# A change to a kernel

A Trainium2 kernel in raw Bass. Each change is traced through the code before it is run; then its result is given, and at the end why.

## The inputs

From the reference program:

~~~python
D_MODEL = 1024
BATCH = 1
SEQ = 256
DEPTH = 1
HEAD_DIM = 64
DSA_GROUPS = ((128, 1), (512, 4), (2048, 16))
DSA_HEADS_PER_GROUP = 4
DSA_HEADS = DSA_HEADS_PER_GROUP * len(DSA_GROUPS)
MOBA_HEADS = 8
MOBA_BLOCK = 256
MOBA_TOPK = 3
MOBA_Q_CHUNK = 64
D_FF = ((8 * D_MODEL // 3 + 127) // 128) * 128
DSA_WIDTH = DSA_HEADS * HEAD_DIM
MOBA_WIDTH = MOBA_HEADS * HEAD_DIM
DSA_OUT = DSA_HEADS_PER_GROUP * HEAD_DIM
IN_WIDTH = 3 * DSA_WIDTH + 3 * MOBA_WIDTH + 2 * D_MODEL
EPS = 1e-6
NEG = -1e30
f32 = jnp.float32
DEPTH_2 = 2
N_Q_A = 16
N_KV_A = 2
GROUP_A = N_Q_A // N_KV_A
WINDOW = 128
BLOCK = 128
N_H_B = 16
ROT_DIM = HEAD_DIM // 4
ROPE_THETA = 500000.0
D_FF_2 = -(-8 * D_MODEL // (3 * 256)) * 256
N_MIXERS = 2
N_A = (DEPTH_2 + 1) // 2
N_B = DEPTH_2 // 2
QKV_A = (N_Q_A + 2 * N_KV_A) * HEAD_DIM
QKV_B = 3 * N_H_B * HEAD_DIM
_drawn_inputs = setup_inputs
def setup_inputs(seed=0):
    out = dict(first_inputs(seed))
    for name, value in second_inputs(seed + 1).items():
        if name != "x":
            out[name + "_2"] = value
    return out
def setup_inputs(seed=0):
    import zlib
    import numpy as np
    out = dict(_drawn_inputs(seed))
    spreads = {}
    factors = {'norm_ffn1': 5.695,
     'norm_mix': 6.612,
     'norm_ffn2': 7.26,
     'norm_final': 2.768,
     'ada_b_2': 3.764,
     'norm1_g_2': 4.204,
     'q_norm_a_2': 8.0,
     'k_norm_a_2': 8.0,
     'sinks_a_2': 32.297,
     'norm2_g_2': 6.08}
    for name, (base, spread) in spreads.items():
        noise = np.random.default_rng([zlib.crc32(name.encode()), seed]).standard_normal(out[name].shape)
        drawn = base * np.exp(spread * noise) if base else spread * noise
        out[name] = __import__('jax').numpy.asarray(drawn.astype(out[name].dtype))
    for name, factor in factors.items():
        out[name] = (out[name] * factor).astype(out[name].dtype)
    return out
~~~

## The kernel

This version passes the check below. Parts that the changes do not touch are left out, as marked.

~~~python
from contextlib import ExitStack
import numpy as np
import concourse.bass as bass
from concourse import mybir
P = 128
S = 256
D = 1024
KD = D // P
FF = 2816
KF = FF // P
HD = 64
EPS = 1e-6
# ... lines 13 to 26 left out
TURNS = 3
# ... lines 28 to 62 left out
MIX3_OUTS = [(w, i) for i in range(KD) for w in ("k3", "v3", "q3")]
# ... lines 64 to 80 left out
LAST = {o: i for i, (o, k) in enumerate(TILES)}
# ... lines 82 to 105 left out
for _name, _n in (("g_ffn1", 8), ("g_mix", 8), ("g_ffn2", 8), ("g_fin", 8), ("n1", 16), ("n2", 16), ("adab", 96),
                  ("gq", 1), ("gqp", 1), ("gk", 1), ("gkp", 1), ("sink", 16)):
    VEC[_name] = (sum(n for _, n in VEC.values()), _n)
NVEC = sum(n for _, n in VEC.values())
CON = {}
for _name, _n in (("ident", P), ("ones", P), ("perm", P), ("tri", P), ("dmask", 3 * P), ("mask2", S), ("blk", 2),
                  ("invf", 1), ("dist", 4 * S)):
    CON[_name] = (sum(n for _, n in CON.values()), _n)
NCON = sum(n for _, n in CON.values())
def constants():
# ... lines 116 to 120 left out
    put("ident", i == j)
    put("ones", np.ones((P, P)))
# ... lines 123 to 128 left out
    put("tri", i > j)
# ... lines 130 to 177 left out
def two_blocks(nc: bass.Bass, x_in, stream, ada, con_in, c_in, pos_in, out):
    with ExitStack() as ctx:
        def sb(name, shape, dt=F32, scope=ctx):
            return scope.enter_context(nc.sbuf_tensor(name, shape, dt))
# ... lines 182 to 208 left out
        ps = ctx.enter_context(nc.psum_tensor("ps", [P, 8, 512], F32))
# ... lines 210 to 238 left out
        with ExitStack() as scope:
# ... lines 240 to 244 left out
            qt2 = sb("qt2", [P, TURNS, 4, S], F32, scope)
            s2 = sb("s2", [P, 4, 2, 2 + 3 * P], F32, scope)
            pT2 = sb("pT2", [P, 2, 2, 3 * P], F32, scope)
# ... lines 248 to 252 left out
            stk = sb("stk", [P, 32], F32, scope)
            nsink = sb("nsink", [P, 16], F32, scope)
            dgk = sb("dgk", [P, 2, S], F32, scope)
        with ExitStack() as scope:
            k3 = sb("k3", [P, 2, 2, S], F32, scope)
            q3 = sb("q3", [P, 2, 2, S], F32, scope)
            vt3 = sb("vt3", [P, 2, 2, S], F32, scope)
# ... lines 260 to 266 stand in the diff
        raw_in = [sem(f"raw_in{i}") for i in range(RAW)]
        first_in = [sem(f"first_in{i}") for i in range(2)]
        x_part = [sem(f"x_part{i}") for i in range(len(X_PARTS) - 1)]
        cond_in, pos_in_sem, ident_in, con_rest, stored = (sem(n) for n in ("cond_in", "pos_in", "ident_in", "con_rest", "stored"))
        hi_done, lo_done, gemm, ada_done = (sem(n) for n in ("hi_done", "lo_done", "gemm", "ada_done"))
        h_hi, h_lo, x_new, sq_done, ss_done = (sem(n) for n in ("h_hi", "h_lo", "x_new", "sq_done", "ss_done"))
        rs_sum, rs_var, rs_exp, rb_done, rf_exp, rf_done, rt_sum, rt_done, t_done = (
# ... lines 274 to 284 left out
        nsink_ok, sink2, s2_done, low2, exp2, norm2, t2_done, pT2_ok, pv2_done, o2_hi, o2_lo = (
            sem(n) for n in ("nsink_ok", "sink2", "s2_done", "low2", "exp2", "norm2", "t2_done", "pT2_ok", "pv2_done", "o2_hi", "o2_lo"))
        plain3, shifted3, vT3_done, v3_ok, z3_done, zm3, ln3, sp3, zr_hi, zr_lo, c3_done, d3, exp3, pv3_done, o3_hi, o3_lo, tri_ok = (
            sem(n) for n in ("plain3", "shifted3", "vT3_done", "v3_ok", "z3_done", "zm3", "ln3", "sp3", "zr_hi", "zr_lo", "c3_done", "d3", "exp3",
                             "pv3_done", "o3_hi", "o3_lo", "tri_ok"))
# ... lines 290 to 295 left out
        def k(name, i=0, n=None):
            n = CON[name][1] if n is None else n
            return con[:, CON[name][0] + i:CON[name][0] + i + n]
# ... lines 299 to 382 left out
        def _(e):
            at = [0]
            def tiles(upto, begin, operand):
                while at[0] < upto:
# ... lines 387 to 393 left out
                    if o[0] in PAIRED:
                        wh, wl = (ring(w, c, j * P, (j + 2) * P) for w in (whi, wlo))
                        for tt in range(2):
                            b, x_hi, x_lo = bank[:, tt * S:tt * S + S], r_hi[:, tt * P:tt * P + P], r_lo[:, tt * P:tt * P + P]
                            e.matmul(b, x_hi, wh, start=kt == 0 and tt == 0, stop=False, skip_group_check=True)
                            if j == 0 and tt == 0:
                                e.wait_ge(lo_done, c + 2)
                            e.matmul(b, x_hi, wl, start=False, stop=False, skip_group_check=True)
                            mm = e.matmul(b, x_lo, wh, start=False, stop=kt == KD - 1, skip_group_check=True)
                        at[0] = i + 2
                    else:
                        wh, wl = (ring(w, c, j * P, (j + 1) * P) for w in (whi, wlo))
                        shared = o[0] in ("wo2", "wo3") and o[1] % 2 == 1
                        e.matmul(bank, wh, r_hi, start=i == FIRST[o] and not shared, stop=False, skip_group_check=True)
                        e.matmul(bank, wh, r_lo, start=False, stop=False, skip_group_check=True)
                        if j == 0 or i == CH // 2 and c == 0:
                            e.wait_ge(lo_done, c + 2 if i else 1)
                        mm = e.matmul(bank, wl, r_hi, start=False, stop=i == LAST[o], skip_group_check=True)
                        at[0] = i + 1
                    if at[0] - 1 in MARKS:
                        mm.then_inc(gemm, 1)
# ... lines 415 to 425 left out
            def sums(s):
# ... lines 427 to 430 left out
                for i in range(n):
                    mm = e.matmul(bank[:, i * S:(i + 1) * S], k("ones"), ss[i][:], start=True, stop=True, skip_group_check=True)
                mm.then_inc(rs_sum, 1)
                e.wait_ge(rs_sum, s + 1)
            def root_columns():
                e.wait_ge(rb_done, 2)
                for tt in range(2):
                    mm = e.matmul(ps[:, 7, tt:tt + 1], Rb[:, tt * P:(tt + 1) * P], k("ident", 0, 1), start=True, stop=True, skip_group_check=True)
                mm.then_inc(rt_sum, 1)
# ... lines 440 to 485 left out
            def turn(dst, src, n):
                for j in range(n):
                    mm = e.transpose(dst[:, j * P:(j + 1) * P], src(j), k("ident"))
                return mm
            def times_values(pT, value, first, last):
                bank = ps[:, 7, :]
                for tt, cols in enumerate((slice(0, S), slice(P, S))):
                    for hh in range(2):
                        mm = e.matmul(bank[HD * hh:HD * hh + HD, cols], value(tt, hh), pT(hh)[:, S * tt:S + P * tt],
                                      start=first and tt == 0, stop=last and tt == 1, skip_group_check=True)
                return mm
            def mix1():
# ... lines 498 to 511 left out
                def upto(tick, tile=0):
                    tiles(c0 + tick * CH + tile, begin, operand)
                def scores(q, jp, hh):
                    half = slice(HD * hh, HD * hh + HD)
                    e.wait_ge(scaled1, SCALED1[("qa", 4 + jp)])
                    if q:
                        e.wait_ge(low1, 2 * q)
                    for tt in range(2):
                        for g in range(3):
                            i = 2 * g + jp
                            dst = ps[:, 3, g * P:(g + 1) * P] if tt == 0 else ps[:, 4 + g // 2, g % 2 * S:g % 2 * S + S]
                            mm = e.matmul(dst, q1[half, i, P * tt:P * tt + P], k1[half, i, 0:P + P * tt], start=True, stop=True,
                                          skip_group_check=True)
                    mm.then_inc(s1_done, 1)
                def pair_scores(p):
# ... lines 527 to 529 left out
                    for part in range(2):
                        for hh in range(2):
                            half = slice(HD * hh, HD * hh + HD)
                            mm = e.matmul(ps[:, 3 + hh, P * part:P + 2 * P * part], q1[half, i, P * part:P * part + P], k1[half, i, 0:P + P * part],
                                          start=True, stop=True, skip_group_check=True)
                    mm.then_inc(s1_done, 1)
                def keys_first(n, src):
                    if n:
                        e.wait_ge(pT1_ok, n)
                    turn(ps[:, 6, :], lambda j: src[:, j * P:(j + 1) * P], 3).then_inc(t1_done, 1)
                def outputs(no, i, turned, first, last):
                    e.wait_ge(pT1_ok, turned)
                    times_values(lambda hh: pT1[:, hh, :], lambda tt, hh: v1[:, tt, i * P + HD * hh:i * P + HD * hh + HD], first,
                                 last).then_inc(pv1_done, 1)
                def turns(jp, tick):
                    upto(tick)
# ... lines 546 to 549 left out
                    for g in range(3):
                        for hh in range(2):
                            u = 2 * g + hh
                            upto(tick + u // 4, u % 4 * 2)
                            if g and hh == 0:
                                outputs(3 * jp + g - 1, 2 * g - 2 + jp, 6 * jp + u, g == 1, False)
                            keys_first(6 * jp + u, sA[:, hh, g, :])
                    upto(tick + 1, 4)
                    outputs(3 * jp + 2, 4 + jp, 6 * jp + 6, False, True)
                upto(0, SUM_AT[1])
                sums(1)
                upto(5)
                root_columns()
                for q, (tick, jp, hh) in enumerate(SETS):
                    upto(tick)
                    scores(q, jp, hh)
                    if hh == 1:
                        turns(jp, tick + 3)
                for tick, p in PAIRS:
                    upto(tick)
                    pair_scores(p)
                    if p:
                        pair_turns(p - 1, upto, keys_first, outputs, tick, 3)
                pair_turns(3, upto, keys_first, outputs, 39, 6)
                upto(46)
            def pair_turns(p, upto, keys_first, outputs, tick, tile):
                upto(tick, tile)
# ... lines 577 to 579 left out
                for hh in range(2):
                    upto(tick, tile + 2 * hh)
                    keys_first(12 + 2 * p + hh, sA[:, hh, p % 2, :])
                upto(tick, tile + 4)
                outputs(6 + p, 6 + p, 12 + 2 * p + 2, True, True)
# ... lines 585 to 629 left out
            def mix2():
# ... lines 631 to 646 left out
                products = heads_product(3, o2hi, o2lo, o2_hi, o2_lo, free)
                def upto(tick, tile=0):
                    tiles(c0 + min(tick * CH + tile, 10 * CH), begin, operand)
                    if tick >= 10:
                        tiles(c0 + tick * CH + tile, *products)
                def turn_queries(n, w1, w2):
                    e.wait_ge(shifted2, 1 + 2 * n + 2 if n else 2)
                    if n == 2:
                        e.wait_ge(kT2_ok, 1)
                    elif n:
                        e.wait_ge(du2, n)
                    bank = ps[:, 2, :]
                    e.matmul(bank[:, 0:S], k("perm"), w1, start=True, stop=True, skip_group_check=True)
                    for tt in range(2):
                        mm = e.matmul(bank[:, S + 2 * tt:S + 2 * tt + 2], w2[:, tt * P:(tt + 1) * P], k("blk"), start=True, stop=True,
                                      skip_group_check=True)
                    mm.then_inc(x2_done, 1)
                def key_roots():
                    e.wait_ge(dgk_ok, 1)
                    e.wait_ge(du2, 2)
                    for hh in range(2):
                        mm = e.matmul(ps[HD * hh:HD * hh + HD, 2, 0:S], k("ones", 0, HD), dgk[:, hh, :], start=True, stop=True,
                                      skip_group_check=True)
                    mm.then_inc(kb2_done, 1)
                def scores(i):
                    e.wait_ge(f2, i + 2)
                    if i == 0:
                        e.wait_ge(kT2_ok, 1)
                        e.wait_ge(plain2, 5)
                    else:
                        e.wait_ge(low2, 4 * i)
                    for part in range(2):
                        for hh in range(2):
                            half = slice(HD * hh, HD * hh + HD)
# ... lines 681 to 695 stand in the diff
                        e.wait_ge(o2_lo, i)
                    else:
                        e.wait_ge(v2_ok, 1)
                    times_values(lambda hh: pT2[:, i % 2, hh, :], lambda tt, hh: v2[:, tt, HD * hh:HD * hh + HD], True, True).then_inc(pv2_done, 1)
                upto(0, SUM_AT[3])
                sums(3)
                upto(4)
                turn_queries(0, kt2[:, 1, :], kt2[:, 2, :])
                upto(4, 2)
                e.wait_ge(shifted2, 3)
# ... lines 706 to 728 stand in the diff
                operand = normed(5, S + 2)
                def begin(o, new):
                    n = MIX3_OUTS.index(o)
                    if new and n < 3:
                        e.wait_ge(x_new, 4 * KD + n + 1)
                    if new and n >= 5:
                        e.wait_ge(plain3, {5: 2, 6: 0, 7: 1}.get(n, n - 3) + 1)
                    return ps[:, mix3_bank(o), 0:S + 2]
                def free(m):
                    if m < 6:
# ... lines 739 to 744 stand in the diff
                    if tick >= 24:
# ... lines 746 to 754 stand in the diff
                    if i:
                        e.wait_ge(zm3, 2 * i)
                    for part in range(2):
                        for hh in range(2):
                            half = slice(HD * hh, HD * hh + HD)
                            mm = e.matmul(ps[:, 3 + hh, S * part:S + P * part], k3[half, b, 1, P * part:P * part + P], q3[half, b, 1, P * part:S],
                                          start=True, stop=True, skip_group_check=True)
                    mm.then_inc(z3_done, 1)
                def behind(i):
                    for hh in range(2):
                        n, c = 2 * (i % 2) + hh, ps[:, 5 + hh, :]
                        e.wait_ge(zr_lo, 2 * i + hh + 1)
                        if i == 0 and hh == 0:
                            e.wait_ge(tri_ok, 1)
                            e.wait_ge(plain3, 5)
# ... lines 770 to 797 stand in the diff
                mm = e.matmul(ps[:, 7, 0:S], Rb[:, 0:P], Rb[:], start=True, stop=True, skip_group_check=True)
            mm.then_inc(warmed, 1)
            ffn(0)
            down(0)
            mix1()
            up()
            wout()
# ... lines 805 to 813 left out
        def _(e):
            at = [1]
            def lo(upto):
                while at[0] < len(SEQ) and (SEQ[at[0]][0] == "a" or SEQ[at[0]][1] <= upto):
# ... lines 818 to 847 left out
            def rows_anew(s, part):
                e.wait_ge(rb_done, s + 1)
                a, b = part * KD // 2, (part + 1) * KD // 2
# ... lines 851 to 986 left out
            def rope_angles():
# ... lines 988 to 1003 left out
                for part in (c1, c2, c3):
                    then(e.scalar_tensor_tensor(b, c, -part, b, ALU.mult, ALU.add))
# ... lines 1006 to 1015 left out
            def mix1():
# ... lines 1017 to 1076 left out
                def heads_lo(n):
                    e.wait_ge(y1_hi, n + 1)
                    e.tensor_tensor(y1lo[:, n, :], ps[:, 7, 0:S], y1hi[:, n, :].bitcast(F32), ALU.subtract).then_inc(y1_lo, 1)
# ... lines 1080 to 1083 left out
                for t in range(46):
# ... lines 1085 to 1094 left out
                    for q, (tick, jp, hh) in enumerate(SETS):
# ... lines 1096 to 1099 left out
                        if hh and t == tick + 5:
                            heads_lo(jp)
                    for tick, p in PAIRS:
                        if t == tick + 3:
                            heads_lo(2 + p)
# ... lines 1105 to 1144 left out
            def mix2():
                c0 = C0["mix2"]
                e.tensor_scalar(nsink[:], v("sink", 0, 16), -1.0, None, ALU.mult).then_inc(nsink_ok, 1)
                def plain(o, dst, bias):
# ... lines 1149 to 1153 left out
                    e.tensor_tensor(dst, bank[:, 0:S], Rb[:], ALU.mult).then_inc(plain2, 1)
# ... lines 1155 to 1164 left out
                def key_roots():
                    e.wait_ge(r2_ok, 1)
                    for hh in range(2):
                        for tt in range(2):
                            g = e.tensor_scalar(dgk[:, hh, tt * P:(tt + 1) * P], k("ident"), stk[:, 2 * tt + hh:2 * tt + hh + 1], None, ALU.mult)
                    g.then_inc(dgk_ok, 1)
# ... lines 1171 to 1174 left out
                def softened(i):
# ... lines 1176 to 1179 left out
                    for hh in range(2):
                        for tt in range(2):
                            s = s2[:, b, hh, (1 if tt == 0 else 2 + P):(1 + P if tt == 0 else 2 + 3 * P)]
# ... lines 1183 to 1185 left out
                def normed(i):
# ... lines 1187 to 1190 left out
                    for hh in range(2):
                        e.wait_ge(v_step.sem, v_step.n - 1 + hh)
                        for tt in range(2):
                            s = s2[:, b, hh, (1 if tt == 0 else 2 + P):(1 + P if tt == 0 else 2 + 3 * P)]
                            t = e.tensor_scalar(s, s, mx2[:, b, hh, 4 + tt:5 + tt], None, ALU.mult)
                    t.then_inc(norm2, 1)
                def heads_lo(i):
                    e.wait_ge(o2_hi, i + 1)
                    e.tensor_tensor(o2lo[:, i, :], ps[:, 7, 0:S], o2hi[:, i, :].bitcast(F32), ALU.subtract).then_inc(o2_lo, 1)
                for t in range(1, 18):
# ... lines 1201 to 1215 left out
                    if t == 4:
                        roots(0, stk, None)
                        key_roots()
                    if 0 <= t - 7 < KD:
                        normed(t - 7)
                    if t - 10 in WO2_AT:
                        residuals(3, WO2_AT[t - 10], c0 + t + 3)
# ... lines 1223 to 1233 stand in the diff
                    if t == 12:
                        modulate(1)
                    if t == 14:
                        shift_lo(1)
                for ms in ((2, 3), (4, 5), (6, 7)):
                    residuals(3, ms, c0 + 20)
                lo(c0 + 21)
            def mix3():
                c0 = C0["mix3"]
                def plain(o):
# ... lines 1244 to 1249 left out
                    if i > 1:
                        if w[0] == "v":
                            e.wait_ge(vT3_done, i - 1)
# ... lines 1253 to 1256 left out
                    e.tensor_tensor((k3, q3, vt3)[j][:, b, 0, :], bank[:, 0:S], Rb[:], ALU.mult).then_inc(plain3, 1)
                def masked(i):
# ... lines 1259 to 1261 left out
                    for hh in range(2):
                        e.tensor_tensor(z3[:, 2 * (i % 2) + hh, 0, :], ps[:, 3 + hh, 0:3 * P], k("dmask"), ALU.add).then_inc(zm3, 1)
                def softplus(i):
                    for hh in range(2):
                        z = z3[:, 2 * (i % 2) + hh]
                        e.wait_ge(ln3, 2 * i + hh + 1)
                        e.scalar_tensor_tensor(z[:, 2, :], z[:, 0, :], 0.0, z[:, 1, :], ALU.max, ALU.add).then_inc(sp3, 1)
                    for hh in range(2):
                        z = z3[:, 2 * (i % 2) + hh]
                        v_step.mark(e.scalar_tensor_tensor(z[:, 3, :], z[:, 0, :], 0.0, z[:, 1, :], ALU.min, ALU.subtract))
                def low_part(i):
                    for hh in range(2):
                        n = 2 * (i % 2) + hh
                        e.wait_ge(zr_hi, 2 * i + hh + 1)
                        e.tensor_tensor(zr3[:, n, 1, :], z3[:, n, 2, :], zr3[:, n, 0, :].bitcast(F32), ALU.subtract).then_inc(zr_lo, 1)
                def logs(i):
                    for hh in range(2):
                        z = z3[:, 2 * (i % 2) + hh]
                        e.wait_ge(c3_done, 2 * i + hh + 1)
                        e.tensor_tensor(z[:, 1, :], z[:, 3, :], ps[:, 5 + hh, 0:3 * P], ALU.subtract).then_inc(d3, 1)
                def heads_lo(i):
                    e.wait_ge(o3_hi, i + 1)
                    e.tensor_tensor(o3lo[:, i, :], ps[:, 7, 0:S], o3hi[:, i, :].bitcast(F32), ALU.subtract).then_inc(o3_lo, 1)
                for t in range(1, 32):
                    i, phase = divmod(t - 1, 3)
# ... lines 1287 to 1289 left out
                    if t == 3:
                        for w in ("k3", "v3", "q3"):
                            plain((w, 0))
                    elif t > 3 and i < KD:
                        plain((("k3", "v3", "q3")[phase], i))
                    if t - 24 in WO2_AT:
                        residuals(5, WO2_AT[t - 24], c0 + t + 3)
                    if phase == 1 and 0 < i <= KD:
# ... lines 1298 to 1311 stand in the diff
                        shift_lo(3)
                for ms in ((2, 3), (4, 5), (6, 7)):
                    residuals(5, ms, c0 + 34)
                lo(c0 + 35)
            e.memset(Rb[:], 0.0).then_inc(zeroed, 1)
            v_step.mark(e.memset(shift[:], 0.0))
            e.wait_ge(x_part[0], 16)
# ... lines 1319 to 1338 left out
        def _(e):
            at = [1]
            def hi(upto):
                while at[0] < len(SEQ) and (SEQ[at[0]][0] == "a" or SEQ[at[0]][1] <= upto):
# ... lines 1343 to 1345 left out
                    if kind == "w":
# ... lines 1347 to 1349 left out
                        e.activation(ring(whi, n), raw[:, s % RAW, :], ACT.Copy).then_inc(hi_done, 1)
            def first_hi(i):
# ... lines 1352 to 1354 left out
                e.activation(ring(whi, 0)[:, a], raw[:, 0, a], ACT.Copy).then_inc(hi_done, 1)
            def exp_ln_table():
                e.add_instruction(mybir.InstLoadActFuncSet(name=nc.get_next_instruction_name(), act_func_set_id=EXP_LN_SET))
            def operand_hi(s, m):
# ... lines 1359 to 1362 left out
                e.activation(hhi[:, m, 0:S], x[:, m, :], ACT.Copy, scale=gain(s, m)).then_inc(h_hi, 1)
            def rows_hi(s, c, per, part):
                for m in range(part * KD // 2, (part + 1) * KD // 2):
# ... lines 1366 to 1368 left out
            def squares(s, m):
                for i in range(SQUARES[s]):
                    if m >= 3:
                        e.wait_ge(ss_done, sum_no(s, m - 2, i))
                    dst = ss[i][:] if m == 0 else sq[i][:, m % 2, :]
                    e.activation(dst, x[:, m, :], ACT.Square, scale=v("g_fin", m) if i else 1.0).then_inc(sq_done, 1)
# ... lines 1375 to 1391 left out
            def shift_hi(j):
# ... lines 1393 to 1395 left out
                e.activation(hhi[:, :, S:S + 2], shift[:, layer, half, :, :], ACT.Copy).then_inc(sh_hi, 1)
# ... lines 1397 to 1405 left out
            def hidden_hi(n, f):
                e.wait_ge(hid_f, n * KF + f + 1)
                e.activation(hidhi[:, f, :], hidf[:, f % 3, :], ACT.Copy).then_inc(hid_hi, 1)
# ... lines 1409 to 1452 left out
            def mix1():
                c0 = C0["mix1"]
                def values(i, o):
                    e.wait_ge(gemm, END[o])
                    if i == 0:
                        e.wait_ge(rt_done, 1)
                    bank = ps[:, mix1_bank(o), :]
                    for tt in range(2):
                        t = e.activation(v1[:, tt, i * P:(i + 2) * P], bank[:, tt * S:tt * S + S], ACT.Copy, scale=rtok[:, tt:tt + 1])
                    t.then_inc(valued1, 1)
                def exps(q, hh):
                    s, mx = sA[:, hh], st1[:, hh, :]
                    for tt in range(2):
                        e.wait_ge(low1, 2 * q + tt + 1)
                        e.activation(s[:, :, tokens(tt)], s[:, :, tokens(tt)], ACT.Exp, bias=mx[:, 4 + tt:5 + tt], scale=-1.0,
                                     accum_out=mx[:, 6 + tt:7 + tt]).then_inc(exp1, 1)
# ... lines 1469 to 1474 left out
                def turned(n):
                    e.wait_ge(t1_done, n + 1)
                    if n > 1:
                        e.wait_ge(pv1_done, n // 2)
                    e.activation(pT1[:, n % 2, :], ps[:, 6, 0:3 * P], ACT.Copy).then_inc(pT1_ok, 1)
                def heads_hi(n, product):
                    e.wait_ge(pv1_done, product)
                    e.activation(y1hi[:, n, :], ps[:, 7, 0:S], ACT.Copy).then_inc(y1_hi, 1)
                for t in range(46):
                    if t == 2:
                        estimate(1)
                    if t in (8, 10, 12):
                        values(t - 8, ("va", t - 8))
                    if t == 21:
                        values(6, ("vb", 0))
                    if t == 27:
                        values(8, ("vb", 2))
                    for q, (tick, jp, hh) in enumerate(SETS):
                        if hh and t == tick + 3:
                            for n in range(4):
                                turned(6 * jp + n)
                        if hh and t == tick + 4:
                            for n in range(4, 6):
                                turned(6 * jp + n)
                            heads_hi(jp, 3 * jp + 3)
                    hi(c0 + t + 4)
                    for q, (tick, jp, hh) in enumerate(SETS):
                        if t == tick:
                            exps(q, hh)
                    for tick, p in PAIRS:
                        if t == tick + 2:
                            turned(12 + 2 * p)
                            turned(12 + 2 * p + 1)
                    for tick, p in PAIRS:
                        if t == tick:
                            pair_exps(p)
                        if t == tick + 2:
                            heads_hi(2 + p, 6 + p + 1)
# ... lines 1513 to 1517 left out
            def up():
                c0 = C0["up"]
                def merged_hi(m):
                    e.wait_ge(mg_sum, m + 1)
                    e.activation(mghi[:, m, :], mg[:, m % 2, 0, :], ACT.Copy).then_inc(mg_hi, 1)
# ... lines 1523 to 1543 left out
            def mix2():
# ... lines 1545 to 1553 left out
                    e.wait_ge(a_step.sem, a_step.n)
                    e.activation(st[:, 8:12], st[:, 4:8], ACT.Exp, scale=-0.5).then_inc(exp2r, 1)
                def exps(i):
                    b = i % 4
                    for hh in range(2):
                        for tt in range(2):
                            e.wait_ge(low2, 4 * i + 2 * hh + tt + 1)
# ... lines 1561 to 1571 stand in the diff
                for t in range(1, 18):
                    if t == 2:
                        estimate(3)
                    if t == 12:
                        closing_estimate()
                    if t == 3:
                        shifted(1, kt2[:, 1, :], kt2[:, 2, :], kt2[:, 0, :], stk[:, 30:31])
                        shifted(2, vt2[:, 1, :], None, vt2[:, 0, :], stk[:, 31:32])
                    if 0 <= t - 3 < KD:
                        i = t - 3
                        if i >= TURNS:
                            e.wait_ge(f2, i - TURNS + 2)
                        shifted(i + 3, qt2[:, i % TURNS, 0, :], qt2[:, i % TURNS, 1, :], q2[:, i, :], st2[:, i, 30:31])
                    if t == 4:
                        estimate_roots(0, stk)
                        e.wait_ge(vT2_done, 1)
                        e.activation(v2[:], ps[:, 6, 0:S].rearrange("p (t f) -> p t f", t=2), ACT.Copy).then_inc(v2_ok, 1)
# ... lines 1589 to 1602 stand in the diff
                        operands(4, WO2_AT[t - 10])
                for ms in ((2, 3), (4, 5), (6, 7)):
                    operands(4, ms)
# ... lines 1606 to 1612 stand in the diff
                    e.wait_ge(plain3, MIX3_OUTS.index((w, i)) + 1)
                    e.activation(buf[:, b, 1, :], buf[:, b, 0, :], ACT.Identity, bias=st3[:, b, j:j + 1],
                                 scale=HD ** -0.5 if w[0] == "q" else 1.0).then_inc(shifted3, 1)
                def log_terms(i):
                    for hh in range(2):
                        z = z3[:, 2 * (i % 2) + hh]
                        e.wait_ge(zm3, 2 * i + hh + 1)
# ... lines 1620 to 1624 left out
                def high_part(i):
                    for hh in range(2):
                        n = 2 * (i % 2) + hh
                        e.wait_ge(sp3, 2 * i + hh + 1)
                        e.activation(zr3[:, n, 0, :], z3[:, n, 2, :], ACT.Copy).then_inc(zr_hi, 1)
                def exps(i):
                    for hh in range(2):
# ... lines 1632 to 1637 stand in the diff
                for t in range(1, 32):
                    i, phase = divmod(t - 1, 3)
                    if t == 2:
                        estimate(5)
                    if t == 3:
                        for w in ("k3", "v3", "q3"):
                            shifted(w, 0)
                    elif t > 3 and i < KD:
                        shifted(("k3", "v3", "q3")[phase], i)
                    if phase == 1:
# ... lines 1648 to 1663 stand in the diff
                        operands(6, WO2_AT[t - 24])
                for ms in ((2, 3), (4, 5), (6, 7)):
                    operands(6, ms)
                hi(c0 + 36)
            exp_ln_table()
            operand_hi(0, 0)
            first_hi(0)
# ... lines 1671 to 1697 left out
        def _(e):
# ... lines 1699 to 1723 left out
                    e.wait_ge(rope_ok, 1)
                e.tensor_tensor(w3, w1, rope[:, cos, :], ALU.mult).then_inc(cos2, 1)
            def rotated(n, w0, w3, w4):
                e.wait_ge(cos2, n + 1)
                e.wait_ge(du2, n + 1)
                e.tensor_tensor(w0, w3, w4, ALU.add).then_inc(f2, 1)
# ... lines 1730 to 1736 stand in the diff
                z.then_inc(sink2, 1)
            sums(0, range(1, KD))
            sums(1, range(1, KD))
            biases()
            sums(2, range(1, KD))
            sums(3, range(1, KD))
            for i in range(4):
# ... lines 1744 to 1746 left out
            for i in range(KD):
                w = qt2[:, i % TURNS]
# ... lines 1749 to 1757 left out
def layout(inputs):
# ... lines 1759 to 1771 left out
    w["q3"], w["k3"], w["v3"] = (a["wqkv_b_2"][0][:, i * D:(i + 1) * D] for i in range(3))
# ... lines 1773 to 1808 left out
~~~

## The check

Each version is built for the chip and then run in the instruction-level simulator with its race detector on. The run must end, and the outputs must be finite and agree with the reference within bounds. A version can fail by a data race, a semaphore race, a deadlock, NaN or inf, wrong values, a read of memory that it has not written, or a refusal by the build. The simulator fills memory that was never written with NaN and refuses most reads of bytes that still belong to an earlier tile.

## Change 1, to the kernel above

~~~diff
--- before.py
+++ after.py
@@ -260,7 +260,7 @@
             v3 = sb("v3", [P, 2, 2, P], F32, scope)
             z3 = sb("z3", [P, 4, 4, 3 * P], F32, scope)
             zr3 = sb("zr3", [P, 4, 2, 3 * P], F32R, scope)
-            trir = sb("trir", [P, P], F32R, scope)
+            trir = sb("trir", [P, 2, P], F32R, scope)
             o3hi = sb("o3hi", [P, KD, S], F32R, scope)
             o3lo = sb("o3lo", [P, KD, S], F32R, scope)
             st3 = sb("st3", [P, 2, 4], F32, scope)
@@ -681,15 +681,19 @@
                             mm = e.matmul(ps[:, 3 + hh, P * part:P + 2 * P * part], q2[half, i, P * part:P * part + P], kT2[half, 0:P + P * part],
                                           start=True, stop=True, skip_group_check=True)
                     mm.then_inc(s2_done, 1)
-                def keys_first(i, hh):
+                def keys_first(i):
                     e.wait_ge(norm2, i + 1)
-                    n = 2 * i + hh
-                    if n:
-                        e.wait_ge(pT2_ok, n)
+                    if i:
+                        e.wait_ge(pT2_ok, 2 * i)
                     else:
                         e.wait_ge(plain2, 6)
-                    s = s2[:, i % 4, hh, :]
-                    turn(ps[:, 6, :], lambda j: s[:, (1, 2 + P, 2 + 2 * P)[j]:(1, 2 + P, 2 + 2 * P)[j] + P], 3).then_inc(t2_done, 1)
+                    if i:
+                        e.wait_ge(o2_lo, i)
+                    for j in range(6):
+                        dst = ps[:, 6, j * P:(j + 1) * P] if j < 4 else ps[:, 7, (j - 2) * P:(j - 1) * P]
+                        o = (1, 2 + P, 2 + 2 * P)[j % 3]
+                        mm = e.transpose(dst, s2[:, i % 4, j // 3, o:o + P], k("ident"))
+                    mm.then_inc(t2_done, 1)
                 def outputs(i):
                     e.wait_ge(pT2_ok, 2 * i + 2)
                     if i:
@@ -706,23 +710,21 @@
                 turn(ps[:, 6, :], lambda j: vt2[:, 1, j * P:(j + 1) * P], 2).then_inc(vT2_done, 1)
                 upto(4, 6)
                 turn_queries(1, qt2[:, 0, 0, :], qt2[:, 0, 1, :])
-                for t in range(5, 16):
-                    if 0 <= t - 6 < KD:
-                        upto(t)
+                upto(5, 2)
+                key_roots()
+                upto(5, 4)
+                turn_queries(2, qt2[:, 1, 0, :], qt2[:, 1, 1, :])
+                for t in range(6, 16):
+                    upto(t, 1)
+                    if t - 6 < KD:
                         scores(t - 6)
-                    if t == 5:
-                        upto(t, 2)
-                        key_roots()
-                    if 0 <= t - 8 < KD:
-                        upto(t, 3)
+                    if t > 7:
                         outputs(t - 8)
-                    if 0 < t - 4 < KD:
-                        upto(t, 4)
+                    upto(t, 4)
+                    if t - 4 < KD:
                         turn_queries(t - 3, qt2[:, (t - 4) % TURNS, 0, :], qt2[:, (t - 4) % TURNS, 1, :])
-                    for hh in range(2):
-                        if 0 <= t - 7 < KD:
-                            upto(t, 5 + 2 * hh)
-                            keys_first(t - 7, hh)
+                    if 0 <= t - 7 < KD:
+                        keys_first(t - 7)
                 upto(18)
             def mix3():
                 c0 = C0["mix3"] * CH
@@ -739,6 +741,7 @@
                         e.wait_ge(plain3, 22 + m // 2)
                     else:
                         e.wait_ge(zm3, 16)
+                        e.wait_ge(v3_ok, KD)
                 products = heads_product(5, o3hi, o3lo, o3_hi, o3_lo, free)
                 def upto(tick, tile=0):
                     tiles(c0 + min(tick * CH + tile, 24 * CH), begin, operand)
@@ -746,9 +749,12 @@
                         tiles(c0 + tick * CH + tile, *products)
                 def turn_values(i):
                     e.wait_ge(shifted3, 3 * i + 2)
-                    if i > 1:
-                        e.wait_ge(o3_lo, i - 1)
-                    turn(ps[:, 7, :], lambda j: vt3[:, i % 2, 1, j * P:(j + 1) * P], 2).then_inc(vT3_done, 1)
+                    if i:
+                        e.wait_ge(zm3, 2 * i)
+                        e.wait_ge(v3_ok, i)
+                    for j in range(2):
+                        mm = e.transpose(ps[:, 3 + j, 3 * P:4 * P], vt3[:, i % 2, 1, j * P:(j + 1) * P], k("ident"))
+                    mm.then_inc(vT3_done, 1)
                 def scores(i):
                     b = i % 2
                     e.wait_ge(shifted3, 3 * i + 3)
@@ -770,28 +776,32 @@
                         if i:
                             e.wait_ge(d3, 2 * i - 1 + hh)
                         for part in range(2):
-                            e.matmul(c[:, 0:3 * P], trir[:], zr3[:, n, part, :], start=part == 0, stop=False, skip_group_check=True)
-                        e.matmul(c[:, P:S], k("ones"), z3[:, n, 2, S:3 * P], start=False, stop=True, skip_group_check=True).then_inc(c3_done, 1)
+                            e.matmul(c[:, 0:3 * P], trir[:, 0, :], zr3[:, n, part, :], start=part == 0, stop=False, skip_group_check=True)
+                        for part in range(2):
+                            mm = e.matmul(c[:, P:S], trir[:, 1, :], zr3[:, n, part, S:3 * P], start=False, stop=part == 1, skip_group_check=True)
+                        mm.then_inc(c3_done, 1)
                 def outputs(i):
                     e.wait_ge(exp3, 2 * i + 2)
-                    e.wait_ge(v3_ok, min(i + 2, KD))
+                    e.wait_ge(v3_ok, i + 1)
+                    if i:
+                        e.wait_ge(o3_lo, i)
                     times_values(lambda hh: z3[:, 2 * (i % 2) + hh, 1, :], lambda tt, hh: v3[:, i % 2, tt, HD * hh:HD * hh + HD], True,
                                  True).then_inc(pv3_done, 1)
                 upto(0, SUM_AT[5])
                 sums(5)
-                for i in range(KD + 2):
-                    if 0 < i <= KD:
-                        upto(3 * i + 1)
-                        scores(i - 1)
+                for i in range(1, KD + 1):
+                    upto(3 * i + 1)
+                    if i > 2:
+                        outputs(i - 3)
                     if i > 1:
-                        upto(3 * i + 2, 2)
-                        outputs(i - 2)
-                    if 0 < i <= KD:
-                        upto(3 * i + 3, 6)
-                        behind(i - 1)
-                    if i < KD:
-                        upto(3 * i + 3, 7)
-                        turn_values(i)
+                        behind(i - 2)
+                    turn_values(i - 1)
+                    scores(i - 1)
+                upto(27, 6)
+                outputs(KD - 2)
+                behind(KD - 1)
+                upto(29, 2)
+                outputs(KD - 1)
                 upto(32)
             e.wait_ge(zeroed, 1)
             for _ in range(WARM):
@@ -1223,11 +1233,11 @@
                     lo(c0 + t + 3)
                     if 0 <= t - 6 < KD:
                         softened(t - 6)
+                    if 0 <= t - 8 < KD:
+                        heads_lo(t - 8)
                     if 0 <= t - 4 < KD:
                         i = t - 4
                         partner(i + 1, qt2[:, i % TURNS, 3, :], 1, st2[:, i, :])
-                    if 0 <= t - 8 < KD:
-                        heads_lo(t - 8)
                     if 0 <= t - 4 < KD:
                         i = t - 4
                         roots(i + 1, st2[:, i, :], -(HD ** -0.5))
@@ -1298,14 +1308,18 @@
                         softplus(i - 1)
                     lo(c0 + t + 3)
                     if phase == 0 and 0 < i <= KD:
+                        if i > 2:
+                            heads_lo(i - 3)
+                        if i > 1:
+                            logs(i - 2)
                         masked(i - 1)
-                    if phase == 1:
-                        if 0 < i <= KD:
-                            low_part(i - 1)
-                        if i > 1:
-                            heads_lo(i - 2)
-                    if phase == 2 and 0 < i <= KD:
-                        logs(i - 1)
+                    if phase == 1 and 0 < i <= KD:
+                        low_part(i - 1)
+                    if t == 27:
+                        heads_lo(KD - 2)
+                        logs(KD - 1)
+                    if t == 29:
+                        heads_lo(KD - 1)
                     if t == 25:
                         modulate(3)
                     if t == 27:
@@ -1561,11 +1575,13 @@
                             s = s2[:, b, hh, (0 if tt == 0 else 1 + P):(1 + P if tt == 0 else 2 + 3 * P)]
                             e.activation(s, s, ACT.Exp, bias=mx2[:, b, hh, tt:tt + 1], scale=-1.0,
                                          accum_out=mx2[:, b, hh, 2 + tt:3 + tt]).then_inc(exp2, 1)
-                def turned(i, hh):
-                    e.wait_ge(t2_done, 2 * i + hh + 1)
+                def turned(i):
+                    e.wait_ge(t2_done, i + 1)
                     if i > 1:
                         e.wait_ge(pv2_done, i - 1)
-                    e.activation(pT2[:, i % 2, hh, :], ps[:, 6, 0:3 * P], ACT.Copy).then_inc(pT2_ok, 1)
+                    both = pT2[:, i % 2].rearrange("p h c -> p (h c)")
+                    e.activation(both[:, 0:4 * P], ps[:, 6, :], ACT.Copy).then_inc(pT2_ok, 1)
+                    e.activation(both[:, 4 * P:6 * P], ps[:, 7, S:2 * S], ACT.Copy).then_inc(pT2_ok, 1)
                 def heads_hi(i):
                     e.wait_ge(pv2_done, i + 1)
                     e.activation(o2hi[:, i, :], ps[:, 7, 0:S], ACT.Copy).then_inc(o2_hi, 1)
@@ -1589,14 +1605,12 @@
                     if 0 <= t - 8 < KD:
                         heads_hi(t - 8)
                     hi(c0 + t + 4)
-                    if 0 <= t - 7 < KD:
-                        turned(t - 7, 0)
                     if 0 <= t - 6 < KD:
                         exps(t - 6)
+                    if 0 <= t - 7 < KD:
+                        turned(t - 7)
                     if 0 <= t - 4 < KD:
                         estimate_roots(t - 4 + 1, st2[:, t - 4, :])
-                    if 0 <= t - 7 < KD:
-                        turned(t - 7, 1)
                     if t == 13:
                         shift_hi(1)
                     if t - 10 in WO2_AT:
@@ -1606,7 +1620,8 @@
                 hi(c0 + 22)
             def mix3():
                 c0 = C0["mix3"]
-                e.activation(trir[:], k("tri"), ACT.Copy).then_inc(tri_ok, 1)
+                e.activation(trir[:, 0, :], k("tri"), ACT.Copy)
+                e.activation(trir[:, 1, :], k("ones"), ACT.Copy).then_inc(tri_ok, 1)
                 def shifted(w, i):
                     j, b = "kqv".index(w[0]), i % 2
                     buf = (k3, q3, vt3)[j]
@@ -1632,6 +1647,10 @@
                         z = z3[:, 2 * (i % 2) + hh, 1, :]
                         e.wait_ge(d3, 2 * i + hh + 1)
                         e.activation(z, z, ACT.Exp).then_inc(exp3, 1)
+                def values(i):
+                    e.wait_ge(zm3, 2 * i + 2)
+                    e.wait_ge(vT3_done, i + 1)
+                    e.activation(v3[:, i % 2, :, :], ps[:, 3:5, 3 * P:4 * P], ACT.Copy).then_inc(v3_ok, 1)
                 def heads_hi(i):
                     e.wait_ge(pv3_done, i + 1)
                     e.activation(o3hi[:, i, :], ps[:, 7, 0:S], ACT.Copy).then_inc(o3_hi, 1)
@@ -1648,16 +1667,18 @@
                         if 0 < i <= KD:
                             high_part(i - 1)
                     hi(c0 + t + 4)
-                    if phase == 1 and i > 1:
-                        heads_hi(i - 2)
                     if phase == 0 and 0 < i <= KD:
+                        if i > 2:
+                            heads_hi(i - 3)
+                        if i > 1:
+                            exps(i - 2)
+                        values(i - 1)
                         log_terms(i - 1)
-                    if phase == 2:
-                        if 0 < i <= KD:
-                            exps(i - 1)
-                        if i < KD:
-                            e.wait_ge(vT3_done, i + 1)
-                            e.activation(v3[:, i % 2, :, :], ps[:, 7, 0:S].rearrange("p (t f) -> p t f", t=2), ACT.Copy).then_inc(v3_ok, 1)
+                    if t == 27:
+                        heads_hi(KD - 2)
+                        exps(KD - 1)
+                    if t == 29:
+                        heads_hi(KD - 1)
                     if t == 26:
                         shift_hi(3)
                     if t - 24 in WO2_AT:
@@ -1730,7 +1751,7 @@
             def sinks(i):
                 e.wait_ge(nsink_ok, 1)
                 if i >= 4:
-                    e.wait_ge(t2_done, 2 * (i - 4) + 2)
+                    e.wait_ge(t2_done, i - 3)
                 for hh in range(2):
                     for c in (0, P + 1):
                         z = e.tensor_copy(s2[:, i % 4, hh, c:c + 1], nsink[:, i + KD * hh:i + KD * hh + 1])
~~~

### Trace

1. Hunks in order.
- `trir` grows from `[P, P]` to `[P, 2, P]`, 512 bytes more per partition.
- mix2 `keys_first(i)`: six transposes into bank 6 and bank 7 columns 256:512, with one `t2_done` per head pair.
- mix2 PE loop: reordered, with t=5 peeled off.
- mix3 `free`: adds `v3_ok >= KD`.
- mix3 `turn_values`: moves from bank 7 to banks 3 and 4, columns 384:512.
- `behind`: the fp32 ones product becomes two F32R products.
- mix3 `outputs` waits and PE loop: `outputs` lags by two, `behind` by one.
- DVE mix2: `heads_lo` comes before `partner`. DVE mix3: `logs` and `heads_lo` move.
- ACT mix2: `turned(i)` makes two copies. ACT mix3: `trir` is written twice, `values` is new, `exps` and `heads_hi` move.
- `sinks`: waits on `t2_done, i - 3`.

2. Is the six-way layout right? j=0..3 lands in bank 6 at 0, 128, 256, 384. j=4 gives `(j-2)*P` = 256 and j=5 gives 384 in bank 7. `both` holds 768 columns: 0:512 from bank 6, and 512:768 from `ps[:, 7, S:2 * S]`. Head 0 takes j=0,1,2 and head 1 takes j=3,4,5, matching `pT2[:, i%2, hh, :]`. No transpose crosses a bank, and the merged dimensions are contiguous.

3. Does bank 7 collide in mix2? `keys_first(i)` waits `o2_lo >= i`, which `heads_lo(i-1)` posts after `o2_hi >= i`, so both readers of columns 0:256 are finished. For i=3 that is `o2_lo >= 3` and `pT2_ok >= 6`. ACT reads only after `t2_done >= i+1`. `outputs(i)` writes bank 7 after `pT2_ok >= 2i+2`, meaning both copies, and after `o2_lo`. Its `start` clears bits, not data. For i=0, `norm2 >= 1` follows ACT's `exps(0)` at t=6, which sits behind the `v2` read of bank 6 at t=4. Other users of bank 7 at that moment are in left-out lines.

4. Are the counts consistent? `turned` posts two `pT2_ok` per pair, so `2 * i` and `2 * i + 2` still mean whole pairs. `t2_done` ends at 8. `sinks(4)` waits 1, the pair that used slot 0; `sinks(7)` waits 4. The second copy of `turned(0)` posts 2, which `outputs(0)` needs. `pT2` slot reuse waits `pv2_done >= i-1`, meaning `outputs(i-2)`.

5. Can mix2 stall? Take t=8. PE issues scores(2), outputs(0), turn_queries(5), keys_first(1). outputs(0) needs turned(0), ACT at t=7. keys_first(1) needs heads_lo(0), DVE t=8, now ahead of `partner(5)`, and heads_hi(0), first on ACT. exps(2) needs softened(2), which precedes heads_lo on DVE and needs scores(2). turned(1) then runs, followed by estimate_roots(5). `partner(5)` needs turn_queries(5), issued before keys_first. No cycle. t=6: keys_first and outputs are absent. t=15: outputs(7) only, after `upto(15, 1)`. Each scores call now follows one extra tile; at t=13 that is product tile 24. Whether that tile's `free` wants the last softened scores is in left-out lines.

6. Do banks 3 and 4 stay ordered in mix3? `turn_values(i)` waits `zm3 >= 2i` and `v3_ok >= i`, so `masked(i-1)` and `values(i-1)` have both read. `values(i)` waits `zm3 >= 2i+2`, hence after `masked(i)`; ACT and DVE never read a bank together. That zm3 value follows `scores(i)`, so PE has also finished there. scores uses 0:384 and the transposes 384:512. For i=0, `shifted3 >= 2` lies behind DVE's `plain`, queued after all down2 residual reads. The products' claim waits `zm3 16` and `v3_ok 8`.

7. Is `values` a legal operand with free slots? The source is `[P, 2, 128]` over two banks, the destination `[P, 2, 128]`; the advanced-details page of the Trainium skill says one instruction may read several PSUM banks. Slot (i-1)%2 was last read by outputs(i-3). On ACT, `heads_hi(i - 3)` waits `pv3_done >= i-2` just before `values(i-1)`; at i=3 that is `pv3_done >= 1` before values(2). The same wait shields z3 plane 1 from `log_terms(i-1)`.

8. Does the later `behind` expose `zr3` or banks 5 and 6? high_part(i-1) overwrites slot (i-1)%2, last read by behind(i-3). It waits `sp3`, and DVE's softplus(i-1) is queued after logs(i-2), which waited on `c3_done` up to 2(i-2)+2. low_part follows the same queue. `behind(i)` waits `d3 >= 2i-1+hh`, the reader of that very bank. Plane 3 is written by softplus before low_part, whose `zr_lo` leads to `c3_done`, so logs is ordered after it.

9. Are the sums still right? The first two products fill 0:384; the added two accumulate the ones product of columns 256:384 onto 128:256, with no fresh `start`. hi plus lo carries the value, and both operands are F32R written by ACT or DVE. `tri_ok` is posted by the second of two ACT copies; the PSUM page of the Trainium skill gives ScalarE a strict FIFO queue. The first copy is thus behind the marked one's completion.

10. Run mix3 for a cycle. i=1: upto(4), turn_values(0), scores(0). i=2: behind(0) needs low_part(0) at t=5. i=3: outputs(0) needs exps(0), ACT t=7, which needs logs(0), DVE t=7, which needs behind(0). Middle, i=5: outputs(2), behind(3), turn_values(4), scores(4) meet DVE heads_lo(2), logs(3), masked(4) and ACT heads_hi(2), exps(3), values(4), the same order on all three. plain for v(i) waits `vT3_done >= i-1`, posted at tick i-1. i=8: outputs(5), behind(6), turn_values(7), scores(7).

11. Tail: after upto(27, 6), 30 product tiles, outputs(6) has exp3 14 and o3_lo 6 from t=25. behind(7) has low_part(7) from t=26. At t=27 DVE does heads_lo(6), logs(7) and ACT heads_hi(6), exps(7). outputs(7) at (29, 2) sits where it did. Product order is left out; if mix3 shares mix2's order, head 6 came only after 35 tiles in the old mix2, so 30 are safe. Nothing printed contradicts that.

12. Weighing: no printed line yields a fault. Residual risk is in hidden lines: other users of the newly used bank columns, and product order. The riskiest new access is transposing values into score banks 3 and 4, closed by `e.wait_ge(v3_ok, i)` beside `e.wait_ge(zm3, 2 * i)`. The forecast is a pass.

Verdict before the run: it passes the check (chance of passing: 82 in 100).

### Result

The version passed the check.

## Why change 1 passed

A near version failed with a data race:

~~~text
PsumBankConflict: PSUM bank conflict (core 0): PE WRITE(ps) and the earlier Activation READ(ps) both use PSUM bank 7, partitions 0-31, and nothing orders them: the earlier instruction is Activation instruction #486 and engine PE is only synchronized with Activation instructions through #483.
Prior Instruction I-15867 : ACT Activation wait:S[pv2_done]>=1 out=[dt.float32r@o2hi_set:[[2048, 128], [1, 256]]] in=[dt.float32@ps_set+3584:[[4096, 128], [1, 256]], 0, 1, 0] func=ActivationFunctionType.Copy  update:S[o2_hi]++1
[cut]
~~~

From that version to this one:

~~~diff
--- before.py
+++ after.py
@@ -688,6 +688,6 @@
                     else:
                         e.wait_ge(plain2, 6)
-                    if i > 1:
-                        e.wait_ge(o2_lo, i - 1)
+                    if i:
+                        e.wait_ge(o2_lo, i)
                     for j in range(6):
                         dst = ps[:, 6, j * P:(j + 1) * P] if j < 4 else ps[:, 7, (j - 2) * P:(j - 1) * P]
@@ -742,4 +742,5 @@
                     else:
                         e.wait_ge(zm3, 16)
+                        e.wait_ge(v3_ok, KD)
                 products = heads_product(5, o3hi, o3lo, o3_hi, o3_lo, free)
                 def upto(tick, tile=0):
~~~

The easiest break is `keys_first(i)` at i=1. Its transposes j=4 and j=5 now write bank 7, columns 256:512, while the heads of pair 0 are still read from columns 0:256 of that bank. Disjoint columns do not help: by the PSUM page of the Trainium skill, two engines on one bank and quadrant collide at any address.

The near version waited `o2_lo >= i - 1`, and only for i > 1, so `keys_first(1)` had no `o2_lo` wait. The message names the ACT copy that waits `pv2_done>=1`, reads 256 columns of bank 7 and posts `o2_hi`. That is `heads_hi(0)`. It names only "PE WRITE(ps)", so the PE side is likely `keys_first(1)`.

This version waits `o2_lo >= i` whenever i is nonzero. `heads_lo(i-1)` posts that value after waiting `o2_hi >= i`, so both the ACT and the DVE reader are finished. The old kernel was safe because `keys_first` wrote bank 6 only.

The stronger wait closes no cycle. DVE now runs `heads_lo(t - 8)` before `partner`, which needs `turn_queries(t-3)`, and PE issues those queries before `keys_first`.

The second near-version hunk guards the products' reuse of bank space against `values`. Its absence was not run to a failure.

On a chip. No chip run of this version is shown, and a pass in the simulator leaves that open.

The trace in hindsight. The forecast was right. Step 3 decided it: it tied bank 7 to `o2_lo >= i` through both readers, and step 5 showed that the wait ends.

Step 5 is false in "first on ACT": at t=8 `shifted(8, ...)` precedes `heads_hi(0)`. It waits `f2 >= 4`, fed by earlier ticks.

Step 10 is false in "posted at tick i-1": that increment comes in PE iteration i-1, after `upto(3 * (i-1) + 1)`, tick 3i-2.

Steps 3, 5 and 11 rested on left-out lines for other bank 7 users, for `free` at product tile 24 and for product order. The pass settles these for the simulator only. Step 9 took completion of the first `trir` copy from FIFO order.

To carry over. When a PE write moves into spare columns of a PSUM bank in use, check that its waits cover the newest ACT and DVE readers of the whole bank, starting at the first trip where such a reader exists. Then check that the stronger wait closes no cycle.
